# A change to a kernel

A Trainium2 kernel in Tile for eight cores. Each change is traced through the code before it is run; then its result is given, and at the end why.

## The inputs

From the reference program:

~~~python
D_MODEL = 1024
BATCH = 1
SEQ = 256
DEPTH = 2
GRID_W = 64
CTX_LEN = 256
HEAD_DIM = 64
NA_HEADS = 8
NA_WIDTH = NA_HEADS * HEAD_DIM
NA_WIN_ROWS = 8
NA_WIN_COLS = 16
NA_QBLOCK_COLS = 16
NA_KBLOCK_COLS = 2 * NA_WIN_COLS
LRU_WIDTH = D_MODEL // 2
LRU_BLOCKS = 8
LRU_BLOCK = LRU_WIDTH // LRU_BLOCKS
LRU_CONV_W = 4
LRU_C = 8.0
MIX_WIDTH = NA_WIDTH + LRU_WIDTH
MIX_IN_WIDTH = 3 * NA_WIDTH + 2 * LRU_WIDTH
FNET_GROUPS = 4
N_EXPERTS = 16
N_EXPERT_GROUPS = 4
EXPERTS_PER_GROUP = N_EXPERTS // N_EXPERT_GROUPS
TOP_K = 2
D_FF_EXPERT = 512
N_EVEN_LAYERS = (DEPTH + 1) // 2
N_ODD_LAYERS = DEPTH // 2
RMS_EPS = 1e-6
MASK_VALUE = -1e30
kernel_name = "hybrid_na_rglru_fnet_grouped_moe"
~~~

The reference program's inputs, by name, type and shape, before any split over the cores:

~~~text
x: bfloat16 [1, 256, 1024]
c: bfloat16 [1, 1024]
ctx: bfloat16 [1, 256, 1024]
c_ctx: bfloat16 [1024]
ada_w: bfloat16 [2, 1024, 6144]
ada_b: bfloat16 [2, 6144]
norm_mix: bfloat16 [2, 1024]
norm_ffn: bfloat16 [2, 1024]
mix_w_in: bfloat16 [1, 1024, 2560]
mix_w_out: bfloat16 [1, 1024, 1024]
na_q_norm: bfloat16 [1, 64]
na_k_norm: bfloat16 [1, 64]
na_rpb: bfloat16 [1, 8, 15, 31]
lru_conv_w: bfloat16 [1, 4, 512]
lru_conv_b: bfloat16 [1, 512]
lru_gate_r_w: bfloat16 [1, 2, 8, 64, 64]
lru_gate_r_b: bfloat16 [1, 2, 512]
lru_gate_i_w: bfloat16 [1, 2, 8, 64, 64]
lru_gate_i_b: bfloat16 [1, 2, 512]
lru_lambda: bfloat16 [1, 2, 512]
fnet_w_out: bfloat16 [1, 1024, 1024]
router_w: bfloat16 [1024, 16]
router_bias: bfloat16 [16]
moe_w_gate: bfloat16 [2, 16, 1024, 512]
moe_w_up: bfloat16 [2, 16, 1024, 512]
moe_w_down: bfloat16 [2, 16, 512, 1024]
~~~

## The kernel

This version passes the check below. Parts that the changes do not touch are left out, as marked.

~~~python
import contextlib
import ml_dtypes
import numpy as np
import concourse.bass as bass
from concourse import mybir
BF = mybir.dt.bfloat16
ET = mybir.EngineType
I32 = mybir.dt.int32
CAP = 128
F32 = mybir.dt.float32
AF = mybir.ActivationFunctionType
ALU = mybir.AluOpType
AX = mybir.AxisListType
ALL = ("core_a", "core_b", "hbm")
GROUPS = [list(range(8))]
EPS = 1e-6
MASK = -1e30
def input_shard_spec():
    return {
        "c": (None, ALL),
        "c_ctx": (ALL,),
        "ada_w": (None, ALL, None),
# ... lines 23 to 35 left out
def _consts():
# ... lines 37 to 45 left out
    m = np.tile(np.where(ok, 0.0, MASK), (2, 4))
# ... lines 47 to 49 left out
def kernel(tc, ins, outs):
# ... lines 51 to 55 left out
    V, S, G, T, Y = nc.vector, nc.scalar, nc.gpsimd, nc.tensor, nc.sync
    def exchange(pairs, **pat):
        with tc.collective(replica_groups=GROUPS, shared_outs=[d for d, _ in pairs], sems=len(pairs)) as cc:
            ns = [cc.remote_dma_broadcast_einops(d, s, remote_sem=r, **pat) for (d, s), r in zip(pairs, cc.sems)]
            for (d, _), r, n in zip(pairs, cc.sems, ns):
                cc.wait_inc(r, n, acquire=[d])
    with tc.sbuf_pool(name="sb", bufs=1) as sb, tc.psum_pool(name="ps", bufs=1) as ps, tc.manual_schedule():
        def tl(name, shape, dt=BF, **kw):
            return sb.tile(shape, dt, name=name, **kw)
        def pt(name, shape, tag, dt=F32, bufs=1):
            return ps.tile(shape, dt, name=name, tag=tag, bufs=bufs)
# ... lines 67 to 69 left out
        S.dma_start(out=cs_raw[:, 0:1], in_=ins["c"].rearrange("o p -> p o"))
        S.dma_start(out=cs_raw[:, 1:2], in_=ins["c_ctx"].rearrange("(p o) -> p o", o=1))
        S.preload_act_table_set("natural_log_exp_and_others")
        ada = [tl("ada0", [128, 6144], tag="ada")]
        Y.dma_start(out=ada[0][:, 0:2048], in_=ins["ada_w"][0, :, 0:2048])
        xin = tl("xin", [128, 4, 1024], tag="xin")
        win = tl("win", [128, 8, 5, 64], tag="win")
        wsrc = ins["mix_w_in"][0].rearrange("(k p) (c h e) -> p k c h e", p=128, c=5, h=8)
        def load_x(i, nm):
            Y.dma_start(out=xin[:, 2 * i:2 * i + 2, :], in_=ins[nm][0].rearrange("(t p) d -> p t d", p=128))
        def load_win(c):
            sc = (0, 1, 3, 2, 4)[c]
            Y.dma_start(out=win[:, :, c, :], in_=wsrc[:, :, sc, bass.ds(pid, 1), :])
# ... lines 83 to 95 left out
        G.dma_start(out=ident, in_=cm_d[:, 0:128])
        G.dma_start(out=aux_r[0:96, :], in_=ins["ada_b"].rearrange("l (q p) -> (l q) p", p=128))
        G.dma_start(out=aux_r[96:112, :], in_=ins["norm_mix"].rearrange("l (q p) -> (l q) p", p=128))
        G.dma_start(out=aux_r[112:128, :], in_=ins["norm_ffn"].rearrange("l (q p) -> (l q) p", p=128))
        G.dma_start(out=lrow[0:4], in_=bass.AP(ins["lru_conv_w"], 0, [[64, 4], [0, 2], [1, 64]]))
        G.dma_start(out=lrow[4:5], in_=bass.AP(ins["lru_conv_b"], 0, [[0, 1], [0, 2], [1, 64]]))
        G.dma_start(out=lrow[5:6], in_=bass.AP(ins["lru_gate_r_b"], 0, [[0, 1], [64, 2], [1, 64]]))
        G.dma_start(out=lrow[6:7], in_=bass.AP(ins["lru_gate_i_b"], 0, [[0, 1], [64, 2], [1, 64]]))
# ... lines 104 to 132 left out
        fw = tl("fw", [128, 8, 128])
# ... lines 134 to 136 left out
        def load_gu(l):
            for e in range(2):
                for w, nm in ((wg, "moe_w_gate"), (wu, "moe_w_up")):
                    for k in range(8):
                        for a, b in ((0, 512),) if l == 0 or k % 2 else ((0, 256), (256, 512)):
                            Y.dma_start(out=w[l][:, e, k, a:b], in_=ins[nm][l, e, k * 128:(k + 1) * 128, a:b])
        def load_d(l):
            for e in range(2):
                for k in range(4):
                    for a, b in ((0, 512), (512, 768), (768, 1024)):
                        Y.dma_start(out=wd[l][:, e, k, a:b], in_=ins["moe_w_down"][l, e, k * 128:(k + 1) * 128, a:b])
# ... lines 148 to 150 left out
        V.memset(wsink[:], 0.0)
        def warm(n, tile, N=256):
            for _ in range(n):
                T.matmul(tile, ones[:], wsink[:, 0:N], start=True, stop=True)
        wt = pt("wt", [128, 512], "e")
        warm(8, wt[:], 512)
        onesf = tl("onesf", [128, 128], F32)
        V.memset(onesf[:], 1.0)
        epsb = tl("epsb", [128, 1], F32)
        V.memset(epsb[:], EPS)
        xpad = tl("xpad", [128, 2, 260])
        V.memset(xpad[:], 0.0)
        gwd = tl("gwd", [128, 2, 2, 64])
        V.memset(gwd[:], 0.0)
        cf = tl("cf", [128, 2, 2], F32)
        cs = tl("cs", [128, 4])
        S.activation(cf[:, 0], cs_raw[:], AF.Exp, scale=-1.0)
        V.tensor_scalar(cf[:, 0], cf[:, 0], 1.0, None, ALU.add)
        V.reciprocal(cf[:, 0], cf[:, 0])
        V.tensor_tensor(cf[:, 1], cf[:, 0], cs_raw[:], ALU.mult)
        V.tensor_copy(cs[:, 0:2], cf[:, 1])
        V.tensor_tensor(cs[:, 2:4], cf[:, 1], cs[:, 0:2], ALU.subtract)
        identf = tl("identf", [128, 128], F32)
        V.tensor_copy(identf[:], ident)
        m1 = pt("m1", [128, 16, 4], "a")
# ... lines 176 to 186 left out
        ssx = tl("ssx", [128, 4], F32)
        msx = tl("msx", [128, 4], F32)
        rsx = tl("rsx", [128, 4], F32)
        xT = tl("xT", [128, 2, 8, 256], tag="xT")
        junk = tl("junk", [128, 2, 1024], tag="pnj")
        def tr_x(i, h):
            tp = pt("tp", [128, 4, 256], "c", BF, 2)
            for k in range(4):
                for t in range(2):
                    T.transpose(tp[:, k, t * 128:(t + 1) * 128], xin[:, 2 * i + t, (4 * h + k) * 128:(4 * h + k + 1) * 128], ident)
            return tp
        def stats(i):
            s2 = slice(2 * i, 2 * i + 2)
            S.activation(msx[:, s2], ssx[:, s2], AF.Ln, scale=1.0 / 1024, bias=epsb[:, 0:1])
            S.activation(rsx[:, s2], msx[:, s2], AF.Exp, scale=-0.5)
        for t in range(2):
            S.activation(junk[:, 0], xin[:, t, :], AF.Square, accum_out=ssx[:, t:t + 1])
        stats(0)
        for h in range(2):
            tp = tr_x(0, h)
            V.tensor_copy(xT[:, 0, 4 * h:4 * h + 4, :], tp[:])
        auxp = pt("auxp", [128, 128], "b", BF, 2)
        T.transpose(auxp[:], aux_r[:], ident)
        aux = tl("aux", [128, 128], F32)
        V.tensor_copy(aux[:], auxp[:])
        wt = pt("wt", [128, 512], "e")
        warm(11, wt[:], 512)
        md1 = tl("md1", [128, 16, 2], F32)
        V.tensor_reduce(md1[:].rearrange("p a b -> p (a b)"), mr1[:].rearrange("p r f -> p f r"), AX.X, ALU.add)
        V.tensor_tensor(md1[:], md1[:], aux[:, 0:16].unsqueeze(2).broadcast_to([128, 16, 2]), ALU.add)
        A0 = tl("A0", [128, 8, 2], F32)
        V.scalar_tensor_tensor(A0[:], md1[:, 8:16, :], 1.0, aux[:, 96:104].unsqueeze(2).broadcast_to([128, 8, 2]), ALU.add, ALU.mult)
        Bhl = tl("Bhl", [128, 8, 4])
        V.tensor_copy(Bhl[:, :, 0:2], md1[:, 0:8, :])
        V.tensor_tensor(Bhl[:, :, 2:4], md1[:, 0:8, :], Bhl[:, :, 0:2], ALU.subtract)
        wL = tl("wL", [128, 8, 5, 64], tag="wL")
        wC = tl("wC", [128, 8, 3, 64])
        wlo = tl("wlo", [128, 8, 3, 64])
        def abc(s, n):
            return A0[:, :, s:s + 1].broadcast_to([128, 8, n])
        def flat(a):
            return a.rearrange("p c e -> p (c e)")
        qp = [pt(f"qp{t}", [128, 320], "ddab"[t], bufs=(2, 2, 1, 2)[t]) for t in range(4)]
        bwc = pt("bwc", [128, 3, 4], "c", bufs=2)
        for j in range(3):
            n = 128 if j < 2 else 64
            for k in range(8):
                T.matmul(bwc[0:n, j, :], flat(win[:, k])[:, 128 * j:128 * j + n], Bhl[:, k, :], start=(k == 0), stop=(k == 7))
        bw = tl("bw", [128, 2, 3, 2], F32)
        V.memset(bw[64:128, :, 2, :], 0.0)
        for j, n in ((slice(0, 2), 128), (slice(2, 3), 64)):
            V.tensor_copy(bw[0:n, 0, j], bwc[0:n, j, 0:2])
            V.tensor_tensor(bw[0:n, 1, j], bwc[0:n, j, 2:4], bw[0:n, 0, j], ALU.add)
        dgb = tl("dgb", [128, 5, 128], F32, tag="dgb")
        G.tensor_tensor(dgb[:, 0:3], identf[:].unsqueeze(1).broadcast_to([128, 3, 128]), bw[:, 1, :, 0:1].broadcast_to([128, 3, 128]), ALU.mult)
        G.tensor_tensor(dgb[:, 3:5], identf[:].unsqueeze(1).broadcast_to([128, 2, 128]), bw[:, 1, 0:2, 1:2].broadcast_to([128, 2, 128]), ALU.mult)
        wf = tl("wf", [128, 8, 64], F32, tag="kd")
        G.tensor_tensor(wf[:], win[:, :, 1, :], abc(1, 64), ALU.mult)
        G.tensor_tensor(wC[:, :, 1, :], win[:, :, 2, :], abc(1, 64), ALU.mult)
        G.tensor_tensor(wC[:, :, 2, :], win[:, :, 3, :], abc(1, 64), ALU.mult)
        for k in range(8):
            if k in (2, 5):
                V.tensor_scalar(flat(wL[:, k]), flat(win[:, k]), A0[:, k, 0:1], None, ALU.mult)
            else:
                S.activation(flat(wL[:, k]), flat(win[:, k]), AF.Copy, scale=A0[:, k, 0:1])
            V.scalar_tensor_tensor(flat(wlo[:, k, 0:2]), flat(win[:, k, 0:2]), A0[:, k, 0:1], flat(wL[:, k, 0:2]), ALU.mult, ALU.subtract)
            for t in range(2):
                T.matmul(qp[t][:], xT[:, 0, k, t * 128:(t + 1) * 128], flat(wL[:, k]), start=(k == 0), stop=False)
        S.copy(wC[:, :, 0, :], wf[:])
        for h in range(2):
            tp = tr_x(1, h)
            V.tensor_copy(xT[:, 1, 4 * h:4 * h + 4, :], tp[:])
        for t in range(2):
            for k in range(8):
                T.matmul(qp[t][:, 0:128], xT[:, 0, k, t * 128:(t + 1) * 128], flat(wlo[:, k, 0:2]), start=False, stop=(k == 7))
        bwp = pt("bwp", [128, 512], "e")
        T.matmul(bwp[:, 0:320], onesf[:], flat(dgb[:, 0:3])[:, 0:320], start=True, stop=True)
        T.matmul(bwp[:, 320:512], onesf[:], flat(dgb[:, 3:5])[:, 64:256], start=True, stop=True)
        bwb = tl("bwb", [128, 512], F32)
        S.copy(bwb[:], bwp[:])
        V.tensor_tensor(wlo[:, :, 2, :], wf[:], wC[:, :, 0, :], ALU.subtract)
        for t in range(2, 4):
            S.activation(junk[:, 0], xin[:, t, :], AF.Square, accum_out=ssx[:, t:t + 1])
        stats(1)
        lvp = pt("lvp", [128, 16], "c", BF, 2)
        T.transpose(lvp[:, 0:10], lrow[0:10].rearrange("r d j -> r (d j)"), ident[0:10, 0:10])
        lv = tl("lv", [128, 10], F32)
        S.copy(lv[:], lvp[:, 0:10])
        sp = tl("sp", [128, 8], F32)
        S.activation(sp[:, 0:1], lv[:, 7:8], AF.Abs)
        S.activation(sp[:, 1:2], sp[:, 0:1], AF.Exp, scale=-1.0)
        S.activation(sp[:, 2:3], sp[:, 1:2], AF.Ln, bias=1.0)
        S.activation(sp[:, 3:4], lv[:, 7:8], AF.Relu, scale=-1.0)
        wc = tl("wc", [128, 4], F32)
        G.tensor_copy(wc[0:64, :], lv[0:64, 0:4])
        G.tensor_copy(wc[64:128, :], lv[64:128, 3::-1])
        dg = tl("dg", [128, 4, 128])
        G.tensor_tensor(dg[:], identf[:].unsqueeze(1).broadcast_to([128, 4, 128]), wc[:].unsqueeze(2).broadcast_to([128, 4, 128]), ALU.mult)
        for d in range(2):
            G.tensor_copy(gwd[64 * d:64 * d + 64, :, d, :], gwr[64 * d:64 * d + 64])
        gqk = tl("gqk", [128, 1], F32)
        G.tensor_scalar(gqk[:], lv[:, 8:9], lv[:, 9:10], 0.125, ALU.mult, ALU.mult)
        hb = tl("hb", [128, 2], F32)
        G.tensor_scalar(hb[:], lv[:, 5:7], 0.5, None, ALU.mult)
        G.tensor_tensor(sp[:, 4:5], sp[:, 2:3], sp[:, 3:4], ALU.add)
        G.tensor_scalar(sp[:, 5:6], sp[:, 4:5], -4.0, None, ALU.mult)
        for t in range(2):
            xt = [xT[:, 1, k, t * 128:(t + 1) * 128] for k in range(8)]
            for k in range(8):
                T.matmul(qp[2 + t][:, 64:256], xt[k], flat(wC[:, k]), start=(k == 0), stop=False)
            for k in range(8):
                T.matmul(qp[2 + t][:, 64:128], xt[k], wlo[:, k, 2], start=False, stop=(k == 7))
        qx = tl("qx", [128, 4, 320], F32, tag="qx")
        sqk = tl("sqk", [128, 4, 2, 64], F32, tag="sqk")
        V.memset(sqk[:, 2:4, 0, :], 1.0)
        for t in range(2):
            V.scalar_tensor_tensor(qx[:, t, :], qp[t][:], rsx[:, t:t + 1], bwb[:, 0:320], ALU.mult, ALU.add)
        S.activation(sqk[:, 0:2], qx[:, 0:2, 0:128].rearrange("p t (a d) -> p t a d", a=2), AF.Square)
        for t in range(2, 4):
            V.scalar_tensor_tensor(qx[:, t, 64:256], qp[t][:, 64:256], rsx[:, t:t + 1], bwb[:, 320:512], ALU.mult, ALU.add)
        S.activation(sqk[:, 2:4, 1, :], qx[:, 2:4, 64:128], AF.Square)
        xbT = pt("xbT", [64, 2, 256], "e")
        for t in range(4):
            T.transpose(xbT[:, 1 - t // 2, (t % 2) * 128:(t % 2) * 128 + 128], qx[:, t, 128:192], identf[:])
        gbp = pt("gbp", [64, 256], "c", bufs=2)
        for t in range(2):
            T.transpose(gbp[:, t * 128:t * 128 + 128], qx[:, t, 256:320], identf[:])
        md2 = tl("md2", [128, 10, 8], F32)
        Am = tl("Am", [128, 3, 8], F32)
        def ada_mm(l, q0, nq):
            m2 = pt("m2", [128, 48, 2], "a")
            for q in range(nq):
                T.matmul(m2[:, q, :], ada[l][:, (q0 + q) * 128:(q0 + q + 1) * 128], cs[:, 0:4:2], start=True, stop=True)
            return m2
        def ada_send(nm, m2, nq):
            ms = tl("ms" + nm, [128, 2, nq], F32)
            S.copy(ms[:, 0], m2[:, 0:nq, 0])
            V.tensor_tensor(ms[:, 1], m2[:, 0:nq, 1], ms[:, 0], ALU.add)
            mr = tl("mr" + nm, [128, 8, nq], F32)
            exchange([(mr[:], ms[:, 1])], repeat="R p f -> S p R f")
            return mr
        def ada_sum(mr, nq, r0):
            dst = md2[:, r0:r0 + nq // 8, :].rearrange("p a b -> p (a b)")
            V.tensor_reduce(dst, mr[:].rearrange("p r f -> p f r"), AX.X, ALU.add)
            V.tensor_tensor(dst, dst, aux[:, 16 + r0 * 8:16 + r0 * 8 + nq], ALU.add)
        def am(i, q, g0):
            V.scalar_tensor_tensor(Am[:, i, :], md2[:, q, :], 1.0, aux[:, g0:g0 + 8], ALU.add, ALU.mult)
        ss = tl("ss", [128, 4, 2], F32)
        ssf = ss[:].rearrange("p t a -> p (t a)")
        V.tensor_reduce(ssf, sqk[:].rearrange("p t a d -> p (t a) d"), AX.X, ALU.add)
        S.copy(xpad[0:64, :, 2:258], xbT[:])
        V.tensor_copy(xpad[64:128, :, 1:257], xbT[:, :, ::-1])
        rs = tl("rs", [128, 4, 2], F32)
        rsf = rs[:].rearrange("p t a -> p (t a)")
        S.activation(ssf, ssf, AF.Ln, scale=1.0 / 64, bias=epsb[:, 0:1])
        S.activation(rsf, ssf, AF.Exp, scale=-0.5)
        gb = tl("gb", [64, 256], F32)
        S.copy(gb[:], gbp[:])
        m2a = ada_mm(0, 16, 32)
        xcp = pt("xcp", [128, 2, 256], "b", bufs=2)
        for s in range(2):
            for o in range(4):
                T.matmul(xcp[:, s, :], dg[:, o], xpad[:, s, o:o + 256], start=(o == 0), stop=(o == 3))
        msa = tl("msa", [128, 2, 32], F32)
        S.copy(msa[:, 0], m2a[:, 0:32, 0])
        S.preload_act_table(AF.Tanh)
        vb = tl("vb", [128, 4, 64])
        G.tensor_copy(vb[:], qx[:, :, 192:256])
        def dup(i, lo):
            return qx[:, 2 * i:2 * i + 2, lo:lo + 64].unsqueeze(2).broadcast_to([128, 2, 2, 64])
        def rbc(i, a):
            return rs[:, 2 * i:2 * i + 2, a:a + 1].unsqueeze(3).broadcast_to([128, 2, 2, 64])
        qd = tl("qd", [128, 2, 2, 64], F32)
        kd = tl("kd", [128, 4, 2, 64], F32, tag="kd")
        V.tensor_tensor(kd[:, 0:2], dup(0, 64), rbc(0, 1), ALU.mult)
        V.tensor_tensor(kd[:, 2:4], dup(1, 64), rbc(1, 1), ALU.mult)
        V.tensor_tensor(qd[:], dup(0, 0), rbc(0, 0), ALU.mult)
        xcpf = xcp[:].rearrange("p s t -> p (s t)")
        xcb = tl("xcb", [128, 512])
        V.tensor_scalar(xcb[:], xcpf, lv[:, 4:5], None, ALU.add)
        V.tensor_tensor(msa[:, 1], m2a[:, 0:32, 1], msa[:, 0], ALU.add)
        mra = tl("mra", [128, 8, 32], F32)
        exchange([(mra[:], msa[:, 1])], repeat="R p f -> S p R f")
        ada.append(tl("ada1", [128, 6144], tag="ada"))
        for q in range(16):
            Y.dma_start(out=ada[1][:, 384 * q:384 * q + 384], in_=ins["ada_w"][1, :, 384 * q:384 * q + 384])
        load_d(0)
        for k in range(8):
            Y.dma_start(out=fw[:, k], in_=ins["fnet_w_out"][0, k * 128:(k + 1) * 128, :])
        for d in range(3):
            Y.dma_start(out=dft[:, d], in_=dft_d[:, d, :, :])
        load_gu(1)
        kTp = pt("kTp", [128, 512], "c", bufs=2)
        for t in range(4):
            T.transpose(kTp[:, t * 128:(t + 1) * 128], kd[:, t].rearrange("p a d -> p (a d)"), identf[:])
        qTp = pt("qTp", [128, 256], "c", bufs=2)
        for t in range(2):
            T.transpose(qTp[:, t * 128:(t + 1) * 128], qd[:, t].rearrange("p a d -> p (a d)"), identf[:])
        gps = []
        for g in range(2):
            gp = pt(f"gp{g}", [128, 512], "b" if g else "e", bufs=2 if g else 1)
            T.matmul(gp[:], gwd[:, g].rearrange("p d j -> p (d j)"), xcb[:], start=True, stop=True)
            gps.append(gp)
        KH = tl("KH", [128, 512])
        KL = tl("KL", [64, 512])
        QS = tl("QS", [128, 256])
        xc = tl("xc", [128, 512], F32, tag="kd")
        th = [tl(f"th{g}", [128, 512], F32, tag=f"th{g}") for g in range(2)]
        av = tl("av", [128, 512], F32)
        S.copy(KH[:], kTp[:])
        S.activation(th[0][:], gps[0][:], AF.Tanh, scale=0.5, bias=hb[:, 0:1])
        S.activation(th[1][:], gps[1][:], AF.Tanh, scale=0.5, bias=hb[:, 1:2])
        S.activation(av[:], th[0][:], AF.Exp, scale=sp[:, 5:6], bias=sp[:, 5:6])
        V.tensor_scalar(QS[:], qTp[:], gqk[:, 0:1], None, ALU.mult)
        V.scalar_tensor_tensor(QS[64:128, :], qTp[64:128, :], gqk[64:128, 0:1], QS[64:128, :], ALU.mult, ALU.subtract)
        V.tensor_tensor(KL[:], kTp[0:64, :], KH[0:64, :], ALU.subtract)
        g2 = tl("g2", [64, 256], F32)
        G.tensor_tensor(g2[:], gb[:], gb[:], ALU.mult)
        G.tensor_scalar(g2[:], g2[:], 0.7978845608 * 0.044715, 0.7978845608, ALU.mult, ALU.add)
        G.tensor_tensor(g2[:], g2[:], gb[:], ALU.mult)
        gth = tl("gth", [64, 256], F32)
        S.activation(gth[:], g2[:], AF.Tanh)
        V.tensor_scalar(xc[:], xcpf, lv[:, 4:5], None, ALU.add)
        pn = tl("pn", [128, 2, 512], tag="pnj")
        PT = tl("PT", [128, 4, 2, 128])
        mx = tl("mx", [128, 2], F32)
        sm = tl("sm", [128, 2], F32)
        rinv = tl("rinv", [128, 2], F32)
        scs = []
        for t in range(2):
            sc = pt("sc", [128, 512], "d", bufs=2)
            if t == 0:
                warm(8, sc[:, 0:256])
            T.matmul(sc[:], QS[:, t * 128:(t + 1) * 128], KH[:], start=True, stop=False)
            T.matmul(sc[:], QS[0:64, t * 128:(t + 1) * 128], KL[:], start=False, stop=False)
            T.matmul(sc[:, 0:256], flip, rpw[:, 2 - 2 * t:6 - 2 * t].rearrange("p a b -> p (a b)"), start=False, stop=False)
            T.matmul(sc[:, 0:256], ident, maskt, start=False, stop=True)
# ... lines 424 to 471 left out
        def evict_blocks(produce, yb):
            for mp in range(4):
                yp = pt("yp", [128, 2, 256], "b", bufs=2)
                for j in range(2):
                    produce(2 * mp + j, yp[:, j, :])
                o = yb[:, mp // 2, :, (mp % 2) * 2:(mp % 2) * 2 + 2, :].rearrange("p s m t -> p m s t")
                i = yp[:].rearrange("p m (s t) -> p m s t", s=8)
                if mp % 2:
                    S.copy(o, i)
                else:
                    V.tensor_copy(o, i)
        def new_yb():
            return tl("yb", [128, 2, 8, 4, 32], tag="wL")
        def reduce_update(yb, gate, fill=None):
            yr = tl("yr", [128, 2, 8, 128], tag="yr")
            exchange([(yr[:, h], yb[:, h].rearrange("p s m t -> p s (m t)")) for h in range(2)], rearrange="R p S f -> S p R f")
            if fill:
                fill()
            for h in range(2):
                zs = pt("zs", [128, 4, 32], "c", bufs=2)
                if not fill and h == 0:
                    warm(18, zs[:].rearrange("p m t -> p (m t)"), 128)
                for r in range(8):
                    T.matmul(zs[:].rearrange("p m t -> p (m t)"), ident, yr[:, h, r, :], start=(r == 0), stop=(r == 7))
                tz = tl("tz", [128, 4, 32], F32, tag="tz", bufs=2)
                xh = xres[:, 4 * h:4 * h + 4, :]
                V.tensor_tensor(tz[:], zs[:], gate[:, 4 * h:4 * h + 4].unsqueeze(2).broadcast_to([128, 4, 32]), ALU.mult)
                V.tensor_tensor(xh, tz[:], xh, ALU.add)
        def norm(l_i, warmups=6):
            xa = tl("xa", [128, 8, 32], F32, tag="xa")
            for h in range(2):
                b = slice(4 * h, 4 * h + 4)
                S.activation(sq[:, b, :], xres[:, b, :], AF.Square)
                V.tensor_tensor(xa[:, b], xres[:, b], Am[:, l_i, b].unsqueeze(2).broadcast_to([128, 4, 32]), ALU.mult)
            sp_ = pt("sp_", [128, 256], "a")
            warm(warmups, sp_[:])
            for k in range(8):
                T.matmul(sp_[:, 0:32], ones[:], sq[:, k, :], start=(k == 0), stop=(k == 7))
            rt = tl("rt", [128, 32], F32, tag="rt")
            S.activation(rt[:], sp_[:, 0:32], AF.Ln, scale=1.0 / 1024, bias=epsb[:, 0:1])
            S.activation(rt[:], rt[:], AF.Exp, scale=-0.5)
            return xa, rt
        def finish_h(l_i, xa, rt):
            hl = tl("hl", [128, 2, 128], tag="hl", bufs=2)
            bm = md2[:, Bm[l_i], :].unsqueeze(2).broadcast_to([128, 8, 32])
            hx = tl("hx", [128, 8, 32], F32, tag="hx")
            for h in range(2):
                b = slice(4 * h, 4 * h + 4)
                V.tensor_tensor(hx[:, b], xa[:, b], rt[:].unsqueeze(1).broadcast_to([128, 4, 32]), ALU.mult)
                V.tensor_tensor(hl[:, h].rearrange("p (t k) -> p k t", k=4), hx[:, b], bm[:, b], ALU.add)
            return hl
        def send(cc, i, d, s, **pat):
            n = cc.remote_dma_broadcast_einops(d, s, remote_sem=cc.sems[i], **pat)
            cc.wait_inc(cc.sems[i], n, acquire=[d])
        def view(hall):
            return lambda k, t: hall[:, k // 4, 4 * t:4 * t + 4].rearrange("p r (t k) -> p (r t) k", k=4)[:, :, k % 4]
        def router_bias_term(l_i):
            bmx = tl("bmx", [128, 8, 32], F32, tag="hx")
            G.tensor_copy(bmx[:], md2[:, Bm[l_i], :].unsqueeze(2).broadcast_to([128, 8, 32]))
            lp = pt("lpb", [32, 16], "a")
            for k in range(8):
                T.matmul(lp[:], bmx[:, k, :], rwf[:, k, :], start=(k == 0), stop=(k == 7))
            lb = tl("lb", [32, 16], F32, tag="lb")
            S.copy(lb[:], lp[:])
            return lb
        def rt_(name, shape, dt=F32):
            return tl("r_" + name, shape, dt, tag="r_" + name)
        def moe(l, fill=None):
            l_i = 2 * l
            xa, rt = norm(l_i)
            lp = pt("lp", [32, 16], "e")
            for k in range(8):
                T.matmul(lp[:], xa[:, k, :], rwf[:, k, :], start=(k == 0), stop=(k == 7))
            rj = rt_("j", [32, 32])
            rc = rt_("c", [32, 1])
            V.scalar_tensor_tensor(rj[:], rt[0:32, :], 1.0, identf[0:32, 0:32], ALU.mult, ALU.mult, accum_out=rc[:, 0:1])
            s_ = rt_("s", [32, 16])
            V.scalar_tensor_tensor(s_[:], lp[:], rc[:, 0:1], lbs[l][:], ALU.mult, ALU.add)
            S.activation(s_[:], s_[:], AF.Exp, scale=-1.0)
            hl = finish_h(l_i, xa, rt)
            S.preload_act_table(AF.Silu)
            hall = tl("hall", [128, 2, 8, 128], tag="xT")
            gr = tl("gr", [32, 8, 2], tag="gr", bufs=2)
            with tc.collective(replica_groups=GROUPS, shared_outs=[hall[:, 0], hall[:, 1], gr[:]], sems=3) as cc:
# ... lines 556 to 577 left out
                V.scalar_tensor_tensor(
                    msel[:].rearrange("p (g c) -> p g c", c=4), mk[:].unsqueeze(2).broadcast_to([32, 4, 4]), 1e30,
                    sel[:].rearrange("p (g c) -> p g c", c=4), ALU.mult, ALU.add)
                top = rt_("top", [32, 8])
                V.max(top[:], msel[:])
                gt = rt_("gt", [32, 16])
                den = rt_("den", [32, 1])
                V.scalar_tensor_tensor(gt[:], msel[:], top[:, 1:2], s_[:], ALU.is_ge, ALU.mult, accum_out=den[:, 0:1])
                V.reciprocal(den[:], den[:])
                gb_ = rt_("gb", [32, 8, 2], BF)
                V.tensor_scalar(gb_[:].rearrange("p s e -> p (s e)"), gt[:], den[:, 0:1], None, ALU.mult)
                send(cc, 2, gr[:], gb_[:], rearrange="R p S f -> S p R f")
            if fill:
                fill()
            hk = view(hall)
            mb = tl("mb", [128, 4, 1024], tag="xin")
            htok = mb[:, 0:2]
            for t in range(2):
                tp = pt("htp", [128, 8, 128], "c", BF, 2)
                for k in range(8):
                    T.transpose(tp[:, k, :], hk(k, t), ident)
                o = htok[:, t].rearrange("p (k d) -> p k d", k=8)
                if t:
                    S.copy(o, tp[:])
                else:
                    V.tensor_copy(o, tp[:])
            gsum = rt_("gsum", [32, 8])
            V.tensor_tensor(gsum[:], gr[:, :, 0], gr[:, :, 1], ALU.add)
            idb = ident[0:32, 0:32].unsqueeze(1).broadcast_to([32, 8, 32])
            exm = rt_("exm", [32, 8, 32], BF)
            V.scalar_tensor_tensor(exm[:], gsum[:].unsqueeze(2).broadcast_to([32, 8, 32]), 0.0, idb, ALU.is_gt, ALU.mult)
            row = pt("row", [128, 256], "e")
            T.matmul(row[:], ones[0:32, :], exm[:].rearrange("p r t -> p (r t)"), start=True, stop=True)
            exg = rt_("exg", [32, 2, 8, 32], BF)
            for e in range(2):
                G.tensor_tensor(exg[:, e], gr[:, :, e].unsqueeze(2).broadcast_to([32, 8, 32]), idb, ALU.mult)
            cum = tl("cum", [128, 256], F32, tag="th0")
            V.tensor_tensor_scan(cum[:], onesf[:, 0:1].broadcast_to([128, 256]), row[:], 0.0, ALU.mult, ALU.add)
            cnt = tl("cnt", [1, 1], I32, tag="cnt", bufs=2)
            V.tensor_copy(cnt[:], cum[0:1, 255:256])
            slot = tl("slot", [128, 256], tag="slot")
            V.scalar_tensor_tensor(slot[:], cum[:], iota1[:, 0:1], row[:], ALU.is_equal, ALU.mult)
            rv = nc.values_load(cnt[0:1, 0:1], engines=[ET.PE, ET.Activation, ET.DVE],
                                skip_runtime_bounds_check_because="only compared, never used as an address")
            stp = pt("stp", [128, 2, 128], "b", BF, 2)
            for t in range(2):
                T.transpose(stp[:, t, :], slot[:, 128 * t:128 * t + 128], ident)
            tok = tl("tok", [128, 2, 128], tag="tok")
            S.copy(tok[:], stp[:])
            yb = new_yb()
            with tc.If(rv < CAP + 1) as cmp:
                sparse(l, mb, slot, tok, exg, yb)
            with cmp.Else():
                dense(l, hk, exg, yb)
            S.preload_act_table_set("natural_log_exp_and_others")
            if l == 0:
                wd.append(tl("wd1", [128, 2, 4, 1024], tag="wg0"))
                load_d(1)
            reduce_update(yb, md2[:, (3, 9)[l], :], None if l else fill0)
        def gate_rows(exg):
            grow = pt("grow", [128, 2, 256], "a")
            T.matmul(grow[:].rearrange("p e t -> p (e t)"), ones[0:32, :], exg[:].rearrange("p e r t -> p (e r t)"), start=True, stop=True)
            return grow
        def sparse(l, mb, slot, tok, exg, yb):
            htok = mb[:, 0:2]
            xg = mb[:, 2].rearrange("p (k s) -> p k s", k=8)
            for h in range(2):
                xp = pt("xgp", [128, 4, 128], "d", bufs=2)
                for k in range(4):
                    for t in range(2):
                        T.matmul(xp[:, k, :], htok[:, t, (4 * h + k) * 128:(4 * h + k + 1) * 128], tok[:, t, :], start=(t == 0), stop=(t == 1))
                if h:
                    V.tensor_copy(xg[:, 4 * h:4 * h + 4, :], xp[:])
                else:
                    S.copy(xg[:, 4 * h:4 * h + 4, :], xp[:])
            act = tl("act_s", [128, 8, 128], tag="PT")
            aus = []
            gsl = rt_("gsl", [128, 2])
            gj = tl("gj", [128, 256], F32, tag="cum2")
            gd = tl("gd", [128, 2, 128], tag="gd")
            gw = None
            def gated(i):
                V.tensor_tensor(act[:, 2 * i:2 * i + 2, :], aus[i][:], gw[:, i // 2, :].unsqueeze(1).broadcast_to([128, 2, 128]), ALU.mult)
            for i in range(4):
                e, f0 = i // 2, 2 * (i % 2)
                gu = pt("gus", [128, 2, 2, 128], "c", bufs=2)
                for f in range(2):
                    for j, w in enumerate((wg[l], wu[l])):
                        for k in range(8):
                            T.matmul(gu[:, f, j, :], w[:, e, k, (f0 + f) * 128:(f0 + f + 1) * 128], xg[:, k, :], start=(k == 0), stop=(k == 7))
                sl = tl("sls", [128, 2, 128], F32, tag="sl", bufs=2)
                S.activation(sl[:], gu[:, :, 0, :], AF.Silu)
                au = tl(f"aus{i}", [128, 2, 128], F32, tag="aus", bufs=2)
                V.tensor_tensor(au[:], gu[:, :, 1, :], sl[:], ALU.mult)
                aus.append(au)
                if i == 0:
                    grow = gate_rows(exg)
                    for x in range(2):
                        V.scalar_tensor_tensor(gj[:], slot[:], 1.0, grow[:, x, :], ALU.mult, ALU.mult, accum_out=gsl[:, x:x + 1])
                    V.tensor_tensor(gd[:], ident.unsqueeze(1).broadcast_to([128, 2, 128]), gsl[:].unsqueeze(2).broadcast_to([128, 2, 128]), ALU.mult)
                elif i == 1:
                    gw = pt("gw", [128, 2, 128], "e")
                    T.matmul(gw[:].rearrange("p e s -> p (e s)"), ones[:], gd[:].rearrange("p e s -> p (e s)"), start=True, stop=True)
                    gated(0)
                    gated(1)
                else:
                    gated(i)
            ys = mb[:, 3]
            yp = [pt(f"ysp{h}", [128, 512], "d", bufs=2) for h in range(2)]
            order = [(h, i) for i in range(4) for h in range(2)] + [(h, i) for h in range(2) for i in range(4, 8)]
            for h, i in order:
                T.matmul(yp[h][:], act[:, i, :], wd[l][:, i // 4, i % 4, 512 * h:512 * h + 512], start=(i == 0), stop=(i == 7))
            for h in range(2):
                S.copy(ys[:, 512 * h:512 * h + 256], yp[h][:, 0:256])
                V.tensor_copy(ys[:, 512 * h + 256:512 * h + 512], yp[h][:, 256:512])
            evict_blocks(lambda m, o: T.matmul(o, ys[:, m * 128:(m + 1) * 128], slot[:], start=True, stop=True), yb)
        def dense(l, hk, exg, yb):
            gsr = tl("gsr", [128, 2, 256], tag="cum2")
            S.copy(gsr[:], gate_rows(exg)[:])
            act = tl("act", [128, 2, 4, 256], tag="qx")
            for e in range(2):
                for f in range(4):
                    gu = pt("gu", [128, 2, 256], "d", bufs=2)
                    for i, w in enumerate((wg[l], wu[l])):
                        for t in range(2):
                            for k in range(8):
                                T.matmul(gu[:, i, 128 * t:128 * t + 128], w[:, e, k, f * 128:(f + 1) * 128], hk(k, t), start=(k == 0), stop=(k == 7))
                    sl = tl("sl", [128, 256], F32, tag="sl", bufs=2)
                    S.activation(sl[:], gu[:, 0, :], AF.Silu)
                    au = tl("au", [128, 256], F32, tag="aus", bufs=2)
                    V.tensor_tensor(au[:], gu[:, 1, :], sl[:], ALU.mult)
                    V.tensor_tensor(act[:, e, f, :], au[:], gsr[:, e, :], ALU.mult)
            def produce(m, o):
                for i in range(8):
                    e, f = i // 4, i % 4
                    T.matmul(o, wd[l][:, e, f, m * 128:(m + 1) * 128], act[:, e, f, :], start=(i == 0), stop=(i == 7))
            evict_blocks(produce, yb)
        MM = tl("MM", [128, 8, 2, 128], tag="win")
        gf = tl("gf", [128, 1], F32)
        def fill0():
            for k in range(8):
                g, at = k // 2, k % 2
                mp = pt("mp", [128, 2, 128], "d", bufs=2)
                for ci in range(2):
                    for bt in range(2):
                        T.matmul(mp[:, ci, :], dft[:, ci, bt, at * 128:at * 128 + 128], fw[:, g * 2 + bt, :], start=(bt == 0), stop=(bt == 1))
                if k % 2:
                    S.copy(MM[:, k], mp[:])
                else:
                    V.tensor_copy(MM[:, k], mp[:])
            ada_sum(mrb, 48, 4)
            am(1, 5, 104)
            am(2, 8, 120)
            V.tensor_copy(gf[:], md2[:, 6, bass.ds(pidv, 1)])
            lbs.append(router_bias_term(2))
        S.preload_act_table_set("natural_log_exp_and_others")
        lbs = [router_bias_term(0)]
        yb = new_yb()
        evict_blocks(lambda m, o: T.matmul(o, wo[:, m * 128:(m + 1) * 128], mixs[:], start=True, stop=True), yb)
        reduce_update(yb, md2[:, 0, :])
        mrb = None
        def fill_ada():
            nonlocal mrb
            mrb = ada_send("b", ada_mm(1, 0, 48), 48)
        moe(0, fill_ada)
        hl = finish_h(1, *norm(1))
        hall = tl("hall", [128, 2, 8, 128], tag="xT")
        exchange([(hall[:, h], hl[:, h]) for h in range(2)], repeat="R p f -> S p R f")
        hk = view(hall)
        U = tl("U", [128, 2, 256])
        for t in range(2):
            up = pt("up", [128, 256], "b", bufs=2)
            if t == 0:
                warm(16, up[:])
            for k in range(8):
                T.matmul(up[:], hk(k, t), MM[:, k].rearrange("p c n -> p (c n)"), start=(k == 0), stop=(k == 7))
            if t:
                S.copy(U[:, t, :], up[:])
# ... lines 756 to 785 left out
~~~

## The check

Each version is built for the chip and then run in the instruction-level simulator with its race detector on. The run must end, and the outputs must be finite and agree with the reference within bounds. A version can fail by a data race, a semaphore race, a deadlock, NaN or inf, wrong values, a read of memory that it has not written, or a refusal by the build. The simulator fills memory that was never written with NaN and refuses most reads of bytes that still belong to an earlier tile. Tile gives a tile its slot at its first write; tiles of one tag take their slots in the order in which the code first writes them, while other ready work may be reordered; a deadlock over slots is found when the kernel is built.

## Change 1, to the kernel above

~~~diff
--- before.py
+++ after.py
@@ -158,7 +158,7 @@
         V.memset(onesf[:], 1.0)
         epsb = tl("epsb", [128, 1], F32)
         V.memset(epsb[:], EPS)
-        xpad = tl("xpad", [128, 2, 260])
+        xpad = tl("xpad", [128, 2, 261])
         V.memset(xpad[:], 0.0)
         gwd = tl("gwd", [128, 2, 2, 64])
         V.memset(gwd[:], 0.0)
@@ -210,7 +210,7 @@
         aux = tl("aux", [128, 128], F32)
         V.tensor_copy(aux[:], auxp[:])
         wt = pt("wt", [128, 512], "e")
-        warm(11, wt[:], 512)
+        warm(4, wt[:], 512)
         md1 = tl("md1", [128, 16, 2], F32)
         V.tensor_reduce(md1[:].rearrange("p a b -> p (a b)"), mr1[:].rearrange("p r f -> p f r"), AX.X, ALU.add)
         V.tensor_tensor(md1[:], md1[:], aux[:, 0:16].unsqueeze(2).broadcast_to([128, 16, 2]), ALU.add)
@@ -227,6 +227,26 @@
         def flat(a):
             return a.rearrange("p c e -> p (c e)")
         qp = [pt(f"qp{t}", [128, 320], "ddab"[t], bufs=(2, 2, 1, 2)[t]) for t in range(4)]
+        wf = tl("wf", [128, 8, 64], F32, tag="kd")
+        G.tensor_tensor(wf[:], win[:, :, 1, :], abc(1, 64), ALU.mult)
+        G.tensor_tensor(wC[:, :, 1, :], win[:, :, 2, :], abc(1, 64), ALU.mult)
+        G.tensor_tensor(wC[:, :, 2, :], win[:, :, 3, :], abc(1, 64), ALU.mult)
+        for k in range(8):
+            if k in (0, 3, 6):
+                S.activation(flat(wL[:, k]), flat(win[:, k]), AF.Copy, scale=A0[:, k, 0:1])
+            else:
+                V.tensor_scalar(flat(wL[:, k]), flat(win[:, k]), A0[:, k, 0:1], None, ALU.mult)
+            for t in range(2):
+                T.matmul(qp[t][:], xT[:, 0, k, t * 128:(t + 1) * 128], flat(wL[:, k]), start=(k == 0), stop=False)
+        for k in range(8):
+            V.scalar_tensor_tensor(flat(wlo[:, k, 0:2]), flat(win[:, k, 0:2]), A0[:, k, 0:1], flat(wL[:, k, 0:2]), ALU.mult, ALU.subtract)
+        S.copy(wC[:, :, 0, :], wf[:])
+        for t in range(2, 4):
+            S.activation(junk[:, 0], xin[:, t, :], AF.Square, accum_out=ssx[:, t:t + 1])
+        stats(1)
+        for h in range(2):
+            tp = tr_x(1, h)
+            V.tensor_copy(xT[:, 1, 4 * h:4 * h + 4, :], tp[:])
         bwc = pt("bwc", [128, 3, 4], "c", bufs=2)
         for j in range(3):
             n = 128 if j < 2 else 64
@@ -240,34 +260,10 @@
         dgb = tl("dgb", [128, 5, 128], F32, tag="dgb")
         G.tensor_tensor(dgb[:, 0:3], identf[:].unsqueeze(1).broadcast_to([128, 3, 128]), bw[:, 1, :, 0:1].broadcast_to([128, 3, 128]), ALU.mult)
         G.tensor_tensor(dgb[:, 3:5], identf[:].unsqueeze(1).broadcast_to([128, 2, 128]), bw[:, 1, 0:2, 1:2].broadcast_to([128, 2, 128]), ALU.mult)
-        wf = tl("wf", [128, 8, 64], F32, tag="kd")
-        G.tensor_tensor(wf[:], win[:, :, 1, :], abc(1, 64), ALU.mult)
-        G.tensor_tensor(wC[:, :, 1, :], win[:, :, 2, :], abc(1, 64), ALU.mult)
-        G.tensor_tensor(wC[:, :, 2, :], win[:, :, 3, :], abc(1, 64), ALU.mult)
-        for k in range(8):
-            if k in (2, 5):
-                V.tensor_scalar(flat(wL[:, k]), flat(win[:, k]), A0[:, k, 0:1], None, ALU.mult)
-            else:
-                S.activation(flat(wL[:, k]), flat(win[:, k]), AF.Copy, scale=A0[:, k, 0:1])
-            V.scalar_tensor_tensor(flat(wlo[:, k, 0:2]), flat(win[:, k, 0:2]), A0[:, k, 0:1], flat(wL[:, k, 0:2]), ALU.mult, ALU.subtract)
-            for t in range(2):
-                T.matmul(qp[t][:], xT[:, 0, k, t * 128:(t + 1) * 128], flat(wL[:, k]), start=(k == 0), stop=False)
-        S.copy(wC[:, :, 0, :], wf[:])
-        for h in range(2):
-            tp = tr_x(1, h)
-            V.tensor_copy(xT[:, 1, 4 * h:4 * h + 4, :], tp[:])
+        V.tensor_tensor(wlo[:, :, 2, :], wf[:], wC[:, :, 0, :], ALU.subtract)
         for t in range(2):
             for k in range(8):
                 T.matmul(qp[t][:, 0:128], xT[:, 0, k, t * 128:(t + 1) * 128], flat(wlo[:, k, 0:2]), start=False, stop=(k == 7))
-        bwp = pt("bwp", [128, 512], "e")
-        T.matmul(bwp[:, 0:320], onesf[:], flat(dgb[:, 0:3])[:, 0:320], start=True, stop=True)
-        T.matmul(bwp[:, 320:512], onesf[:], flat(dgb[:, 3:5])[:, 64:256], start=True, stop=True)
-        bwb = tl("bwb", [128, 512], F32)
-        S.copy(bwb[:], bwp[:])
-        V.tensor_tensor(wlo[:, :, 2, :], wf[:], wC[:, :, 0, :], ALU.subtract)
-        for t in range(2, 4):
-            S.activation(junk[:, 0], xin[:, t, :], AF.Square, accum_out=ssx[:, t:t + 1])
-        stats(1)
         lvp = pt("lvp", [128, 16], "c", BF, 2)
         T.transpose(lvp[:, 0:10], lrow[0:10].rearrange("r d j -> r (d j)"), ident[0:10, 0:10])
         lv = tl("lv", [128, 10], F32)
@@ -277,11 +273,17 @@
         S.activation(sp[:, 1:2], sp[:, 0:1], AF.Exp, scale=-1.0)
         S.activation(sp[:, 2:3], sp[:, 1:2], AF.Ln, bias=1.0)
         S.activation(sp[:, 3:4], lv[:, 7:8], AF.Relu, scale=-1.0)
-        wc = tl("wc", [128, 4], F32)
-        G.tensor_copy(wc[0:64, :], lv[0:64, 0:4])
-        G.tensor_copy(wc[64:128, :], lv[64:128, 3::-1])
-        dg = tl("dg", [128, 4, 128])
-        G.tensor_tensor(dg[:], identf[:].unsqueeze(1).broadcast_to([128, 4, 128]), wc[:].unsqueeze(2).broadcast_to([128, 4, 128]), ALU.mult)
+        bwp = pt("bwp", [128, 512], "e")
+        T.matmul(bwp[:, 0:320], onesf[:], flat(dgb[:, 0:3])[:, 0:320], start=True, stop=True)
+        T.matmul(bwp[:, 320:512], onesf[:], flat(dgb[:, 3:5])[:, 64:256], start=True, stop=True)
+        bwb = tl("bwb", [128, 512], F32)
+        S.copy(bwb[:], bwp[:])
+        wc = tl("wc", [128, 5], F32)
+        G.memset(wc[:], 0.0)
+        G.tensor_copy(wc[0:64, 0:4], lv[0:64, 0:4])
+        G.tensor_copy(wc[64:128, 1:5], lv[64:128, 3::-1])
+        dg = tl("dg", [128, 5, 128])
+        G.tensor_tensor(dg[:], identf[:].unsqueeze(1).broadcast_to([128, 5, 128]), wc[:].unsqueeze(2).broadcast_to([128, 5, 128]), ALU.mult)
         for d in range(2):
             G.tensor_copy(gwd[64 * d:64 * d + 64, :, d, :], gwr[64 * d:64 * d + 64])
         gqk = tl("gqk", [128, 1], F32)
@@ -305,9 +307,11 @@
         for t in range(2, 4):
             V.scalar_tensor_tensor(qx[:, t, 64:256], qp[t][:, 64:256], rsx[:, t:t + 1], bwb[:, 320:512], ALU.mult, ALU.add)
         S.activation(sqk[:, 2:4, 1, :], qx[:, 2:4, 64:128], AF.Square)
-        xbT = pt("xbT", [64, 2, 256], "e")
+        xbT = pt("xbT", [128, 2, 256], "e")
         for t in range(4):
-            T.transpose(xbT[:, 1 - t // 2, (t % 2) * 128:(t % 2) * 128 + 128], qx[:, t, 128:192], identf[:])
+            s, u = 1 - t // 2, t % 2
+            T.transpose(xbT[0:64, s, u * 128:u * 128 + 128], qx[:, t, 128:192], identf[:])
+            T.transpose(xbT[64:128, s, 128 - u * 128:256 - u * 128], qx[:, t, 128:192], identf[:, ::-1])
         gbp = pt("gbp", [64, 256], "c", bufs=2)
         for t in range(2):
             T.transpose(gbp[:, t * 128:t * 128 + 128], qx[:, t, 256:320], identf[:])
@@ -334,8 +338,7 @@
         ss = tl("ss", [128, 4, 2], F32)
         ssf = ss[:].rearrange("p t a -> p (t a)")
         V.tensor_reduce(ssf, sqk[:].rearrange("p t a d -> p (t a) d"), AX.X, ALU.add)
-        S.copy(xpad[0:64, :, 2:258], xbT[:])
-        V.tensor_copy(xpad[64:128, :, 1:257], xbT[:, :, ::-1])
+        S.copy(xpad[:, :, 2:258], xbT[:])
         rs = tl("rs", [128, 4, 2], F32)
         rsf = rs[:].rearrange("p t a -> p (t a)")
         S.activation(ssf, ssf, AF.Ln, scale=1.0 / 64, bias=epsb[:, 0:1])
@@ -345,13 +348,15 @@
         m2a = ada_mm(0, 16, 32)
         xcp = pt("xcp", [128, 2, 256], "b", bufs=2)
         for s in range(2):
-            for o in range(4):
-                T.matmul(xcp[:, s, :], dg[:, o], xpad[:, s, o:o + 256], start=(o == 0), stop=(o == 3))
+            for o in range(5):
+                T.matmul(xcp[:, s, :], dg[:, o], xpad[:, s, o:o + 256], start=(o == 0), stop=(o == 4))
         msa = tl("msa", [128, 2, 32], F32)
         S.copy(msa[:, 0], m2a[:, 0:32, 0])
         S.preload_act_table(AF.Tanh)
-        vb = tl("vb", [128, 4, 64])
-        G.tensor_copy(vb[:], qx[:, :, 192:256])
+        g2 = tl("g2", [64, 256], F32)
+        G.tensor_tensor(g2[:], gb[:], gb[:], ALU.mult)
+        G.tensor_scalar(g2[:], g2[:], 0.7978845608 * 0.044715, 0.7978845608, ALU.mult, ALU.add)
+        G.tensor_tensor(g2[:], g2[:], gb[:], ALU.mult)
         def dup(i, lo):
             return qx[:, 2 * i:2 * i + 2, lo:lo + 64].unsqueeze(2).broadcast_to([128, 2, 2, 64])
         def rbc(i, a):
@@ -370,11 +375,11 @@
         ada.append(tl("ada1", [128, 6144], tag="ada"))
         for q in range(16):
             Y.dma_start(out=ada[1][:, 384 * q:384 * q + 384], in_=ins["ada_w"][1, :, 384 * q:384 * q + 384])
-        load_d(0)
-        for k in range(8):
-            Y.dma_start(out=fw[:, k], in_=ins["fnet_w_out"][0, k * 128:(k + 1) * 128, :])
+        for k in range(4):
+            Y.dma_start(out=fw[:, 2 * k:2 * k + 2], in_=ins["fnet_w_out"][0, k * 256:(k + 1) * 256, :].rearrange("(k p) c -> p k c", p=128))
         for d in range(3):
             Y.dma_start(out=dft[:, d], in_=dft_d[:, d, :, :])
+        load_d(0)
         load_gu(1)
         kTp = pt("kTp", [128, 512], "c", bufs=2)
         for t in range(4):
@@ -400,13 +405,11 @@
         V.tensor_scalar(QS[:], qTp[:], gqk[:, 0:1], None, ALU.mult)
         V.scalar_tensor_tensor(QS[64:128, :], qTp[64:128, :], gqk[64:128, 0:1], QS[64:128, :], ALU.mult, ALU.subtract)
         V.tensor_tensor(KL[:], kTp[0:64, :], KH[0:64, :], ALU.subtract)
-        g2 = tl("g2", [64, 256], F32)
-        G.tensor_tensor(g2[:], gb[:], gb[:], ALU.mult)
-        G.tensor_scalar(g2[:], g2[:], 0.7978845608 * 0.044715, 0.7978845608, ALU.mult, ALU.add)
-        G.tensor_tensor(g2[:], g2[:], gb[:], ALU.mult)
         gth = tl("gth", [64, 256], F32)
         S.activation(gth[:], g2[:], AF.Tanh)
-        V.tensor_scalar(xc[:], xcpf, lv[:, 4:5], None, ALU.add)
+        G.tensor_scalar(xc[:], xcpf, lv[:, 4:5], None, ALU.add)
+        vb = tl("vb", [128, 4, 64])
+        G.tensor_copy(vb[:], qx[:, :, 192:256])
         pn = tl("pn", [128, 2, 512], tag="pnj")
         PT = tl("PT", [128, 4, 2, 128])
         mx = tl("mx", [128, 2], F32)
@@ -489,7 +492,7 @@
                 fill()
             for h in range(2):
                 zs = pt("zs", [128, 4, 32], "c", bufs=2)
-                if not fill and h == 0:
+                if h == 0:
                     warm(18, zs[:].rearrange("p m t -> p (m t)"), 128)
                 for r in range(8):
                     T.matmul(zs[:].rearrange("p m t -> p (m t)"), ident, yr[:, h, r, :], start=(r == 0), stop=(r == 7))
@@ -536,7 +539,7 @@
             return lb
         def rt_(name, shape, dt=F32):
             return tl("r_" + name, shape, dt, tag="r_" + name)
-        def moe(l, fill=None):
+        def moe(l, fill_a=None, fill_b=None):
             l_i = 2 * l
             xa, rt = norm(l_i)
             lp = pt("lp", [32, 16], "e")
@@ -587,8 +590,8 @@
                 gb_ = rt_("gb", [32, 8, 2], BF)
                 V.tensor_scalar(gb_[:].rearrange("p s e -> p (s e)"), gt[:], den[:, 0:1], None, ALU.mult)
                 send(cc, 2, gr[:], gb_[:], rearrange="R p S f -> S p R f")
-            if fill:
-                fill()
+            if fill_a:
+                fill_a()
             hk = view(hall)
             mb = tl("mb", [128, 4, 1024], tag="xin")
             htok = mb[:, 0:2]
@@ -601,6 +604,8 @@
                     S.copy(o, tp[:])
                 else:
                     V.tensor_copy(o, tp[:])
+            if fill_b:
+                fill_b()
             gsum = rt_("gsum", [32, 8])
             V.tensor_tensor(gsum[:], gr[:, :, 0], gr[:, :, 1], ALU.add)
             idb = ident[0:32, 0:32].unsqueeze(1).broadcast_to([32, 8, 32])
@@ -614,16 +619,16 @@
             cum = tl("cum", [128, 256], F32, tag="th0")
             V.tensor_tensor_scan(cum[:], onesf[:, 0:1].broadcast_to([128, 256]), row[:], 0.0, ALU.mult, ALU.add)
             cnt = tl("cnt", [1, 1], I32, tag="cnt", bufs=2)
-            V.tensor_copy(cnt[:], cum[0:1, 255:256])
+            S.copy(cnt[:], cum[0:1, 255:256])
             slot = tl("slot", [128, 256], tag="slot")
             V.scalar_tensor_tensor(slot[:], cum[:], iota1[:, 0:1], row[:], ALU.is_equal, ALU.mult)
-            rv = nc.values_load(cnt[0:1, 0:1], engines=[ET.PE, ET.Activation, ET.DVE],
-                                skip_runtime_bounds_check_because="only compared, never used as an address")
             stp = pt("stp", [128, 2, 128], "b", BF, 2)
             for t in range(2):
                 T.transpose(stp[:, t, :], slot[:, 128 * t:128 * t + 128], ident)
             tok = tl("tok", [128, 2, 128], tag="tok")
             S.copy(tok[:], stp[:])
+            rv = nc.values_load(cnt[0:1, 0:1], engines=[ET.PE, ET.Activation, ET.DVE],
+                                skip_runtime_bounds_check_because="only compared, never used as an address")
             yb = new_yb()
             with tc.If(rv < CAP + 1) as cmp:
                 sparse(l, mb, slot, tok, exg, yb)
@@ -688,8 +693,7 @@
             for h, i in order:
                 T.matmul(yp[h][:], act[:, i, :], wd[l][:, i // 4, i % 4, 512 * h:512 * h + 512], start=(i == 0), stop=(i == 7))
             for h in range(2):
-                S.copy(ys[:, 512 * h:512 * h + 256], yp[h][:, 0:256])
-                V.tensor_copy(ys[:, 512 * h + 256:512 * h + 512], yp[h][:, 256:512])
+                S.copy(ys[:, 512 * h:512 * h + 512], yp[h][:])
             evict_blocks(lambda m, o: T.matmul(o, ys[:, m * 128:(m + 1) * 128], slot[:], start=True, stop=True), yb)
         def dense(l, hk, exg, yb):
             gsr = tl("gsr", [128, 2, 256], tag="cum2")
@@ -714,17 +718,15 @@
             evict_blocks(produce, yb)
         MM = tl("MM", [128, 8, 2, 128], tag="win")
         gf = tl("gf", [128, 1], F32)
-        def fill0():
-            for k in range(8):
+        def spectrum(k0, k1):
+            for k in range(k0, k1):
                 g, at = k // 2, k % 2
                 mp = pt("mp", [128, 2, 128], "d", bufs=2)
                 for ci in range(2):
                     for bt in range(2):
                         T.matmul(mp[:, ci, :], dft[:, ci, bt, at * 128:at * 128 + 128], fw[:, g * 2 + bt, :], start=(bt == 0), stop=(bt == 1))
-                if k % 2:
-                    S.copy(MM[:, k], mp[:])
-                else:
-                    V.tensor_copy(MM[:, k], mp[:])
+                S.copy(MM[:, k], mp[:])
+        def fill0():
             ada_sum(mrb, 48, 4)
             am(1, 5, 104)
             am(2, 8, 120)
@@ -736,10 +738,16 @@
         evict_blocks(lambda m, o: T.matmul(o, wo[:, m * 128:(m + 1) * 128], mixs[:], start=True, stop=True), yb)
         reduce_update(yb, md2[:, 0, :])
         mrb = None
-        def fill_ada():
+        def fill_a():
+            nonlocal m2b
+            m2b = ada_mm(1, 0, 48)
+            spectrum(0, 4)
+        def fill_b():
             nonlocal mrb
-            mrb = ada_send("b", ada_mm(1, 0, 48), 48)
-        moe(0, fill_ada)
+            mrb = ada_send("b", m2b, 48)
+            spectrum(4, 8)
+        m2b = None
+        moe(0, fill_a, fill_b)
         hl = finish_h(1, *norm(1))
         hall = tl("hall", [128, 2, 8, 128], tag="xT")
         exchange([(hall[:, h], hl[:, h]) for h in range(2)], repeat="R p f -> S p R f")
~~~

### Trace

1. The hunks, in order.
 a. `xpad` goes from [128,2,260] to [128,2,261].
 b. The second `warm` goes from 11 to 4 (tag `e`).
 c. The `wf`, `wC`, `wL`, `wlo` work, `stats(1)` and `tr_x(1, h)` move ahead of `bwc` (tag `c`); `wL` is split differently between S and V.
 d. `wlo[:, :, 2, :]` moves up, and `bwp`/`bwb` (tag `e`) move down past the `sp` activations.
 e. `wc` becomes [128,5] with a memset, and `dg` becomes [128,5,128].
 f. `xbT` becomes [128,2,256], with reversed transposes into partitions 64:128.
 g. One copy fills `xpad`, and the convolution has five taps.
 h. `g2` moves up, `vb` moves down, and `xc` moves from V to G.
 i. The `fw` loads are merged, and `load_d(0)` moves after `dft`.
 j. `reduce_update` warms for h == 0 always.
 k. `moe` takes `fill_a` and `fill_b`; `cnt` moves to S, and `values_load` moves down.
 l. `ys` is copied by S alone, and `fill0` is split into `spectrum`, run from the two fills.

2. Hunks a, e, g: do the taps stay inside the tile and compute the same sums? The last tap reads `xpad[:, s, 4:260]`, and the width is 261. For partitions 0:64 the data sit at 2:258 with taps `lv[0:64, 0:4]` in 0:4, as before; tap 4 is zero. For partitions 64:128 the old data began at 1, so output t with tap o used reversed element t+o-1. Now the data begin at 2 and the tap index is o+1, so the element is t+(o+1)-2 = t+o-1. Tap 0 there is zero from `G.memset(wc[:], 0.0)`. The edges of `xpad` come from its own `V.memset`. Growth is 4 bytes in `xpad`, 4 in `wc`, 256 in `dg`: small.

3. Is the memset of `wc` ordered against the two copies on G? All three are Pool instructions, and each core writes only its own 16 partitions; the copies start at 0 and 64, whole multiples of 16. Tile also tracks the overlapping writes of one tile. The regions are ordered.

4. Hunk f: does the reversed identity reverse the right tokens? A transpose is `in.T @ identity`; with `identf[:, ::-1]`, output column n holds row 127-n. For u = 0 the columns are 128:256, for u = 1 they are 0:128. Token u*128+i should land at 255-u*128-i = (128-u*128)+(127-i), which is where it lands. The output [64,128] starts at partition 64, a legal column start. A bank row holds 2*256*4 = 2048 bytes, one bank. The two halves lie in different quadrants (0-1 and 2-3), and all four (s, u) pairs fill every column, so `S.copy(xpad[:, :, 2:258], xbT[:])` reads only written bytes.

5. Hunks c, d: are accumulation groups or names disturbed? `qp0` and `qp1` take the two slots of tag `d`; k = 0 starts, k = 1..7 accumulate, then `wlo[:, k, 0:2]` closes columns 0:128 with stop at k = 7. The matmuls between go to tags `c` and `e`, other banks, so no `first_mm` clears the open groups. Tag `c` order is now tp, tp, tp, tp, bwc, lvp, gbp; each is read by a copy written before the tile two places on is needed. `wf` is written by G before `S.copy(wC[:, :, 0, :], wf[:])`, and `wC` before `V.tensor_tensor(wlo[:, :, 2, :], ...)`. `bwb` is written before its first reader, the `qx` line. `rsx[:, 2:4]` comes from the earlier `stats(1)`. No unwritten read appears.

6. Hunk h, first part: `g2` reads `gb`, an SBUF tile [64,256] written by `S.copy(gb[:], gbp[:])` above it, and `gth` reads `g2` later. Legal for G: all operands are SBUF. `vb` reads `qx`, also SBUF, and its move leaves it ahead of the printed later reuse of tag `qx` in `dense`.

7. Hunk h, second part: `G.tensor_scalar(xc[:], xcpf, lv[:, 4:5], None, ALU.add)`. Which memory is `xcpf`? It is `xcp[:].rearrange("p s t -> p (s t)")`, and `xcp = pt("xcp", [128, 2, 256], "b", bufs=2)`. `pt` returns `ps.tile(...)`, where `ps` comes from `tc.psum_pool`. So a Pool instruction reads PSUM. The old line used V, which may read PSUM. Could the engine be chosen again later? `G` is `nc.gpsimd`, an explicit engine, not `nc.any`. The Trainium skill's PSUM page states that GpSimd cannot touch PSUM at all, and that an op of that engine with a PSUM operand fails the verifier. No printed line copies `xcp` into SBUF under that name; `xcb` is a separate bf16 tile. The operand is illegal on every schedule.

8. Hunk i: `fw[:, 2k:2k+2]` from rows k*256 to (k+1)*256 as `(k p) c -> p k c` puts row k*256+128j+p at `fw[p, 2k+j]`, the same place as before. All eight blocks are filled for k = 0..3. The partition rearrangement is on the DRAM side; the SBUF side keeps partitions in dim 0.

9. Hunk j: `warm(18, zs, 128)` writes `zs` with start and stop, then r = 0 starts the real sum on the same bytes, which overwrites it. The result is unchanged.

10. Hunk k: `S.copy(cnt[:], cum[0:1, 255:256])` is SBUF to SBUF and precedes `values_load`, which still precedes `tc.If(rv < CAP + 1)`. The `stp` and `tok` work between them touches neither `cnt` nor `cum`.

11. Hunk l: is `m2b` held safely over tag `a`, which has one slot? `ada_mm(1, 0, 48)` fills it in `fill_a`; `ada_send` in `fill_b` reads it; the next tag `a` tile, `grow`, comes after `fill_b`. `m2b = None` runs before `moe(0, fill_a, fill_b)`, so `nonlocal` binds. `mrb` is set before `fill0` calls `ada_sum`. `spectrum(0, 4)` and `spectrum(4, 8)` together fill all eight `MM` blocks, and each `mp` in tag `d` is evicted by S. The `ys` copy covers 512 columns for each h, so `ys` is full. The later call of `moe` for layer 1 falls among left-out lines.

12. Weighing: steps 2 to 6 and 8 to 11 close on the printed lines. Step 7 does not close: `xc` is computed on GpSimd straight from the PSUM tile `xcp`. It depends on no timing and is met while building, ahead of any run. The forecast is that the build will refuse the kernel at that instruction.

Verdict before the run: the build refuses it (chance of passing: 2 in 100).

### Result

The version was refused by the build.

~~~text
ValueError: I-703 (InstTensorScalarPtr): ins[0], tensor 'xcp_548', is in PSUM, which the Pool engine (nc.gpsimd) cannot read or write, and the compiler refuses it. Issue this instruction on nc.vector or nc.scalar, or give it a tensor in SBUF
~~~

## Why change 1 failed

Another version passed the same check. Against the failing version:

~~~diff
--- before.py
+++ after.py
@@ -221,7 +221,7 @@
         V.tensor_tensor(Bhl[:, :, 2:4], md1[:, 0:8, :], Bhl[:, :, 0:2], ALU.subtract)
         wL = tl("wL", [128, 8, 5, 64], tag="wL")
         wC = tl("wC", [128, 8, 3, 64])
-        wlo = tl("wlo", [128, 8, 3, 64])
+        wlo = tl("wlo", [128, 8, 3, 64], tag="wlo")
         def abc(s, n):
             return A0[:, :, s:s + 1].broadcast_to([128, 8, n])
         def flat(a):
@@ -392,12 +392,13 @@
             gp = pt(f"gp{g}", [128, 512], "b" if g else "e", bufs=2 if g else 1)
             T.matmul(gp[:], gwd[:, g].rearrange("p d j -> p (d j)"), xcb[:], start=True, stop=True)
             gps.append(gp)
+        xc = tl("xc", [128, 512], F32, tag="wlo")
         KH = tl("KH", [128, 512])
         KL = tl("KL", [64, 512])
         QS = tl("QS", [128, 256])
-        xc = tl("xc", [128, 512], F32, tag="kd")
         th = [tl(f"th{g}", [128, 512], F32, tag=f"th{g}") for g in range(2)]
         av = tl("av", [128, 512], F32)
+        S.activation(xc[:], xcpf, AF.Identity, bias=lv[:, 4:5])
         S.copy(KH[:], kTp[:])
         S.activation(th[0][:], gps[0][:], AF.Tanh, scale=0.5, bias=hb[:, 0:1])
         S.activation(th[1][:], gps[1][:], AF.Tanh, scale=0.5, bias=hb[:, 1:2])
@@ -407,7 +408,6 @@
         V.tensor_tensor(KL[:], kTp[0:64, :], KH[0:64, :], ALU.subtract)
         gth = tl("gth", [64, 256], F32)
         S.activation(gth[:], g2[:], AF.Tanh)
-        G.tensor_scalar(xc[:], xcpf, lv[:, 4:5], None, ALU.add)
         vb = tl("vb", [128, 4, 64])
         G.tensor_copy(vb[:], qx[:, :, 192:256])
         pn = tl("pn", [128, 2, 512], tag="pnj")
~~~

The refusal comes from `G.tensor_scalar(xc[:], xcpf, lv[:, 4:5], None, ALU.add)`. `G` is `nc.gpsimd`, the Pool engine. `xcpf` is only a rearranged view of `xcp`, which is made by `pt("xcp", [128, 2, 256], "b", bufs=2)`; `pt` allocates from `ps`, the pool opened by `tc.psum_pool`. The first tensor input is therefore PSUM, and the message names it: `ins[0], tensor 'xcp_548'` in an `InstTensorScalarPtr`. The other operands, `lv` and `xc`, are SBUF tiles.

The rule that decides is stated by the PSUM page of the Trainium skill, under which GpSimd has no access to PSUM, and again by the message. The engine is named explicitly, so nothing could route the instruction elsewhere. The version before the change computed the same line on `V`, which may read PSUM; that engine choice was its protection.

The repair deletes the Pool line and adds `S.activation(xc[:], xcpf, AF.Identity, bias=lv[:, 4:5])`. ScalarE may read PSUM, and with the default scale the result is again the input plus the per-partition bias. This cures the fault; it does not merely silence the check. Giving `xc` the tag `wlo` and an earlier place plays no part in the refusal.

On a chip. The build refuses this version, so no program exists and nothing reaches a chip.

The trace in hindsight. Step 7 decided it, following `xcpf` through `xcp` and `pt` to PSUM; the message confirms it.

Step 3 is false in "each core writes only its own 16 partitions" as its reason: cores count from the operand's start, so core 0 serves 64-79 in the copy starting at 64, while core 4 serves them in the memset. Only Tile's tracking of the overlapping writes is left to close it; the passing version keeps these lines.

Step 5 is false in "The matmuls between go to tags `c` and `e`": in the new order only tag `c` (`tp`, `bwc`) lies between, since `bwp` comes after the closing group.

Step 11 leaves the layer 1 call to left-out lines, so step 12 is false in saying that steps "8 to 11 close on the printed lines". The other version's pass settles the remaining doubts for the check only.

To carry over. When a change moves an elementwise instruction from VectorE to GpSimd, trace each operand through its views to the pool that allocated it; any operand in PSUM is refused.
